# A change to a kernel

A Trainium2 kernel in raw Bass. Each change is traced through the code before it is run; then its result is given, and at the end why.

## The inputs

From the reference program:

~~~python
D_MODEL = 1024
BATCH = 1
SEQ = 256
DEPTH = 2
N_A = DEPTH // 2
N_B = DEPTH - N_A
M_HEADS = 4
M_DQK = 128
M_DV = D_MODEL // M_HEADS
M_CHUNK = 64
M_SPLITS = [M_HEADS * M_DQK, 2 * M_HEADS * M_DQK, 2 * M_HEADS * M_DQK + M_HEADS * M_DV,
            2 * M_HEADS * M_DQK + 2 * M_HEADS * M_DV, 2 * M_HEADS * M_DQK + 2 * M_HEADS * M_DV + M_HEADS]
M_IN = 2 * M_HEADS * M_DQK + 2 * M_HEADS * M_DV + 2 * M_HEADS
A_HEADS = 8
A_DH = D_MODEL // A_HEADS
ROT_DIM = A_DH // 4
ROPE_THETA = 500000.0
MOBA_BLOCK = 256
MOBA_TOPK = 3
Q_BLOCK = 128
D_FF = 2816
CONV_W = 3
EPS = 1e-6
D_CONV = 512
CONV_WIDTH = 31
N_HEADS = 8
D_HEAD_OUT = 64
D_ATTN = N_HEADS * D_HEAD_OUT
D_MIX = D_CONV + D_ATTN
Q_LORA = 256
KV_LORA = 128
N_IDX_HEADS = 8
D_IDX = 64
TOPK_MAX = 256
N_BUCKETS = 32
MAX_DISTANCE = 128
SPLIT_SIZES = (D_CONV, D_CONV, D_CONV, Q_LORA, KV_LORA, D_IDX, N_IDX_HEADS, D_ATTN)
D_IN_PROJ = sum(SPLIT_SIZES)
_drawn_inputs = setup_inputs
def setup_inputs(seed=0):
    out = dict(first_inputs(seed))
    for name, value in second_inputs(seed + 1).items():
        if name != "x":
            out[name + "_2"] = value
    return out
def setup_inputs(seed=0):
    import zlib
    import numpy as np
    out = dict(_drawn_inputs(seed))
    spreads = {}
    factors = {'kv_norm': 3.752,
     'k_norm': 4.663,
     'b_norm': 5.331,
     'b_q_norm': 4.8,
     'f_conv_b': 2.697,
     'conv_b_2': 3.037,
     'conv_ln_b_2': 4.277,
     'conv_ln_g_2': 2.87,
     'q_norm_g_2': 3.891,
     'kv_norm_g_2': 4.371,
     'g_post_2': 2.717}
    for name, (base, spread) in spreads.items():
        noise = np.random.default_rng([zlib.crc32(name.encode()), seed]).standard_normal(out[name].shape)
        drawn = base * np.exp(spread * noise) if base else spread * noise
        out[name] = __import__('jax').numpy.asarray(drawn.astype(out[name].dtype))
    for name, factor in factors.items():
        out[name] = (out[name] * factor).astype(out[name].dtype)
    return out
~~~

## The kernel

This version passes the check below. Parts that the changes do not touch are left out, as marked.

~~~python
from contextlib import ExitStack
import numpy as np
import concourse.bass as bass
from concourse import mybir
F32 = mybir.dt.float32
ALU = mybir.AluOpType
ACT = mybir.ActivationFunctionType
AX = mybir.AxisListType
P = 128
T = 256
TB = T // P
D = 1024
DC = D // P
EPS = 1e-6
M_HEADS, M_DQK, M_DV = 4, 128, 256
# ... lines 16 to 24 left out
KV_LORA = 128
TOPK = 64
IDX_ORDER = ((0, 2), (1, 3), (4, 6), (5, 7), (0, 2, 4, 6), (1, 3, 5, 7))
BUCKETS, MAX_DISTANCE = 32, 128
# ... lines 29 to 32 left out
DIAG = P + T
# ... lines 34 to 42 left out
NCOL = -(-_n // P) * P
# ... lines 44 to 50 left out
NTURN = NCOL // P
# ... lines 52 to 89 left out
    bucket = np.where(dist < exact, dist, np.minimum(large, BUCKETS - 1))
    put("bucket", (np.arange(BUCKETS)[:, None] == bucket[None, :]).astype(np.float32))
    return c
def model(nc, I, out):
    with ExitStack() as ctx:
# ... lines 95 to 97 left out
        def S(name):
            if name not in sems:
                sems[name] = ctx.enter_context(nc.semaphore(name))
            return sems[name]
        ring = sb("ring", [P, RING, 2048])
        fring = sb("fring", [P, 2, 3, 2048])
        work = sb("work", [P, 6 * 2048])
        hT = sb("hT", [P, DC, T])
        xg = sb("xg", [P, DC, T])
        sq = sb("sq", [P, DC, T])
        consts = sb("consts", [P, NCONST])
        cols = sb("cols", [P, NCOL])
        ones = sb("ones", [P, T])
        ms = sb("ms", [P, 2 * T])
        lny = sb("lny", [P, 2 * T])
        nwt = sb("nwt", [P, 2 * T])
        rstd = sb("rstd", [P, 2 * T])
        rcol = sb("rcol", [P, TB])
        sml = sb("sml", [P, 192])
        mod = sb("mod", [P, DEPTH, 24])
        cact = sb("cact", [P, 8])
        pb = [ctx.enter_context(nc.psum_tensor(f"bank{i}", [P, 512], F32)) for i in range(8)]
        def W(a, b):
            return work[:, a:b]
        def pc(name, w, at=0):
            a = CONST[name][0] + at
            return consts[:, a:a + w]
        def col(name, i):
            return cols[:, bass.ds(COLS[name][0] + i, 1)]
        def three(ap, n):
            return ap.rearrange("p (a b) -> p a b", a=n)
        ident = pc("ident", P)
        rbc = rstd[:, 0:T]
        rbc2 = rbc.unsqueeze(1).broadcast_to([P, 2, T])
        m_q, m_k = three(W(0, 1024), 4), three(W(1024, 2048), 4)
# ... lines 133 to 143 stand in the diff
        gain_row = nc.dram_tensor("gain_row", (1, D), F32)
        skewed = nc.dram_tensor("bias_skewed", (8, P * (3 * P + 1)), F32)
        pstage = three(W(0, NCOL), NTURN)
# ... lines 147 to 167 left out
        def spaced(at, step):
            return three(W(at, at + 2 * step), 2)[:, :, 0:P]
# ... lines 170 to 210 left out
        def cut(w, c, n=256):
# ... lines 212 to 231 left out
        def slot8(n):
            return slot(n).rearrange("p (k n) -> p k n", k=8)
# ... lines 234 to 259 left out
        ring_count, before = [], []
# ... lines 261 to 265 left out
        def arrived(eng, n):
            eng.wait_ge(S(f"ring{place(n)}"), ring_count[n])
        def product(eng, n):
            eng.wait_ge(S("product"), n + 1)
# ... lines 270 to 289 left out
        def _(sp):
            def load(n):
                if before[n] is not None:
                    product(sp, before[n])
                for dst, src in loads[n]:
                    sp.dma_start(dst, src).then_inc(S(f"ring{place(n)}"), 16)
            def load_up(f, i, par, first=False):
                up = I["f_w_up"][f].rearrange("(k p) n -> p k n", p=P)
                if not first:
                    sp.wait_ge(S("up_done"), FF_STEPS * f + i - 1)
                for j, c in enumerate((i * 256, D_FF + i * 256)):
                    sp.dma_start(fring[:, par, j, :].rearrange("p (k n) -> p k n", k=8),
                                 up[:, :, bass.ds(c, 256)]).then_inc(S(f"f_up{par}"), 16)
# ... lines 303 to 324 left out
            sp.dma_start(ident, I["consts"][:, 0:P]).then_inc(S("ident_in"), 16)
            sp.dma_start(a_norm_rows, I["a_norm"].rearrange("l (c p) -> (l c) p", p=P)).then_inc(S("a_in"), 16)
            first_w = cut(I["a_w_in"][0], 0)
            for m, sem in enumerate(("first_w", "x_in1", "x_in2", "ring0")):
                sp.dma_start(slot8(0)[:, 2 * m:2 * m + 2, :], first_w[:, 2 * m:2 * m + 2, :]).then_inc(S(sem), 16)
            for n in range(1, RING):
# ... lines 331 to 340 stand in the diff
            sp.dma_start(bass.AP(skewed, 0, [[row, P], [P * row, 8], [1, 3 * P]]),
                         bass.AP(scratch, 0, [[0, P], [3 * P, 8], [1, 3 * P]])).then_inc(S("bias_skewed"), 16)
            ffn_loads(0)
            sp.wait_ge(S("up_done"), FF_STEPS)
# ... lines 345 to 352 left out
            sp.wait_ge(S("up_done"), 2 * FF_STEPS)
# ... lines 354 to 385 left out
        def _(act):
            done = [0]
            def link(ins):
                done[0] = done[0] + 1
                ins.then_inc(S("act_step"), 1)
                return done[0]
            def after(n):
                act.wait_ge(S("act_step"), n)
# ... lines 394 to 408 left out
            def root(nn, sums_done, logs_done, bank, size, at=0):
                act.wait_ge(S("ss_done"), sums_done)
                if nn >= 1:
                    act.wait_ge(S("rstd_done"), nn)
                nc.scalar.activation(lny[:, at:at + T], bank, ACT.Ln, scale=1.0 / size, bias=sml[:, 180:181])\
                    .then_inc(S("ln_done"), 1)
                act.wait_ge(S("ln_done"), logs_done)
                guess(nn, lny[:, at:at + T], rstd[:, at:at + T])
# ... lines 417 to 433 left out
            for name, first, r, m in PIECES:
                src = I[name] if name in I else flat[name]
                if name in ("kv_norm", "k_norm"):
                    src = src.rearrange("(c p) -> c p", p=P)
                elif name == "conv_w_2":
                    src = src.rearrange("l j (c p) -> (l j c) p", p=P)
                elif name in I:
                    src = src.rearrange("l (c p) -> (l c) p", p=P)
                elif "conv_w" in name:
                    src = src.rearrange("j c p -> (j c) p")
                act.dma_start(pstage[r % P:r % P + m, r // P, :], src[first:first + m, :])\
                    .then_inc(S("param_in"), 16)
            act.dma_start(consts[:, P:NCONST], I["consts"][:, P:NCONST]).then_inc(S("const_in"), 16)
            act.wait_ge(S("preset"), 3)
            w = I["a_w_in"][0].rearrange("(k p) n -> p k n", p=P)
            act.dma_start(m_gw[:, :, 0:4], w[:, :, 3072:3076]).then_inc(S("gw_in"), 16)
            act.dma_start(m_gw[:, :, 32:36], w[:, :, 3076:3080]).then_inc(S("gw_in"), 16)
            act.dma_start(sml[0:4, 160:161], I["a_b_gates"][0, 0, :].unsqueeze(1)).then_inc(S("gw_in"), 16)
            act.dma_start(sml[32:36, 160:161], I["a_b_gates"][0, 1, :].unsqueeze(1)).then_inc(S("gw_in"), 16)
            act.dma_start(sml[0:BUCKETS, 161:169], I["rel_bias_2"]).then_inc(S("const_in"), 16)
            act.dma_start(sml[:, 64:96], I["k_norm"][0:ROT].partition_broadcast(P)).then_inc(S("gbc_in"), 16)
            act.dma_start(sml[:, 96:128], I["b_q_norm"][0, 0:ROT].partition_broadcast(P)).then_inc(S("gbc_in"), 16)
# ... lines 456 to 483 stand in the diff
            def decay(h):
# ... lines 485 to 521 stand in the diff
                    for v in range(2):
                        for c in range(2):
                            n = 22 * v + 2 * i + c
                            nc.scalar.activation(f_t[v][:, c, :], f_u[:, v, c, 0:T], ACT.Identity,
                                                 bias=col(f"f_conv_b{f}", n),
                                                 scale=col(f"f_conv_w{f}", n)).then_inc(S("tap0_done"), 1)
# ... lines 528 to 764 left out
        def _(pe):
# ... lines 766 to 776 left out
            def token(n, bank, x, x_ready=None):
                arrived(pe, n)
                for b in range(TB):
                    for k in range(DC):
                        if b == 0 and x_ready is not None:
                            x_ready(k)
                        last = mm(bank[:, T * b:T * (b + 1)], x[:, k, P * b:P * (b + 1)], slot8(n)[:, k, :],
                                  start=(k == 0), stop=(k == DC - 1))
                last.then_inc(S("product"), 1)
            def ss(n, bank, src=None):
                pe.wait_ge(S("sum_done"), n)
                mm(bank, ones[:, 0:P], sq[:, 0, :] if src is None else src, start=True, stop=True).then_inc(S("ss_done"), 1)
            def token_rstd(bank):
                for b in range(TB):
                    last = nc.tensor.transpose(bank[:, P * b:P * (b + 1)], rstd[:, P * b:P * (b + 1)], ident)
                last.then_inc(S("rcol_turned"), 1)
# ... lines 793 to 806 left out
            nc.tensor.transpose(pb[7][:, 0:8], a_norm_rows, ident[0:8, 0:8]).then_inc(S("a_norm_turned"), 1)
            turn_x(0)
            pe.wait_ge(S("first_w"), 16)
            for k in range(DC):
# ... lines 811 to 814 left out
                pe.wait_ge(S("xg_ready"), k + 1)
                for c in range(2):
                    last = mm(pb[0][:, T * c:T * (c + 1)], slot8(0)[:, k, P * c:P * (c + 1)], xg[:, k, :],
                              start=(k == 0 and c == 0), stop=(k == DC - 1), skip_group_check=True)
            last.then_inc(S("product"), 1)
# ... lines 820 to 872 stand in the diff
            def m_square_sum(h):
# ... lines 874 to 928 stand in the diff
            for m in range(1, 4):
                feat(12 + m, pb[m], m_y)
# ... lines 931 to 937 left out
            def ffn(f, nth):
                g0 = FF_STEPS * f
                def up_plain(g, par, turn, x_ready, between):
                    pe.wait_ge(S(f"f_up{par}"), 32 * turn)
                    for j in range(2):
                        w = fring[:, par, j, :].rearrange("p (k n) -> p k n", k=8)
                        for c in range(2):
                            for k in range(DC):
# ... lines 946 to 949 left out
                                last = mm(pb[6 + j][:, T * c:T * (c + 1)], w[:, k, P * c:P * (c + 1)],
# ... lines 951 to 957 stand in the diff
                            pe.wait_ge(S("u_ready"), g)
                        if first and c == 0:
                            pe.wait_ge(S("x_s_ready"), f + 1)
                        one, two = pb[4 + 2 * c], pb[5 + 2 * c]
                        for bank, at, w, x in ((one, 0, val[:, 0:4], x_s[:, 0:4, 0:P]),
                                               (one, 1, val[:, 4:8], x_s[:, 4:8, 0:P]),
                                               (one, 2, s_2[par], t_x[1]),
                                               (two, 0, s_1[par], t_x[0]),
                                               (two, 1, gate[:, 0:4], t_x[2]),
# ... lines 967 to 979 stand in the diff
                    w = fring[:, par, 2, :].rearrange("p (k n) -> p k n", k=2)
                    for k in range(2):
                        for m in range(DC):
                            last = mm(pb[m // 2][:, T * (m % 2):T * (m % 2 + 1)], w[:, k, P * m:P * (m + 1)],
                                      f_act[:, par, T * k:T * (k + 1)],
                                      start=(first and k == 0 and m % 2 == 0), stop=(end and k == 1),
                                      skip_group_check=True)
# ... lines 987 to 1322 left out
        def _(dve):
            v = nc.vector
            done = [0, 0]
            def link(ins):
                ins.then_inc(S("dve_step"), 1)
                done[1] += 1
                return done[0] + done[1]
            def after(n):
                dve.wait_ge(S("dve_step"), n)
            def then(ins):
                after(link(ins))
            def mean_square(logs_done, bank, dst, size):
                dve.wait_ge(S("ln_done"), logs_done)
                then(v.tensor_scalar(dst, bank, -0.5 / size, -0.5 * EPS, ALU.mult, ALU.add))
# ... lines 1337 to 1362 left out
            def s_forms(par, turn):
                dve.wait_ge(S(f"f_up{par}"), 32 * turn)
                val, gate = [fring[:, par, j, :].rearrange("p (k n) -> p k n", k=8) for j in range(2)]
                n = link(v.tensor_tensor(s_1[par], gate[:, 0:4], gate[:, 4:8], ALU.add))
                v.tensor_tensor(gate[:, 0:4], val[:, 0:4], gate[:, 0:4], ALU.subtract)
                after(n)
                n = link(v.tensor_tensor(s_2[par], s_1[par], val[:, 0:4], ALU.subtract))
                after(n)
                v.tensor_tensor(s_last[par], val[:, 4:8], s_2[par], ALU.subtract).then_inc(S("s_ready"), 1)
# ... lines 1372 to 1376 left out
            for m in range(4):
                dve.wait_ge(S("x_turned"), m + 1)
# ... lines 1379 to 1406 stand in the diff
            then(v.tensor_tensor_scan(B, ones[0:4, :], lf, 0.0, ALU.mult, ALU.add))
            then(v.tensor_tensor(c, rows[0:4, 0, :], B, ALU.subtract))
# ... lines 1409 to 1451 stand in the diff
            r0, r1 = rows[0:4, 0, :], rows[0:4, 1, :]
            then(v.tensor_copy(r0, pb[6][0:4, 0:T]))
# ... lines 1454 to 1456 left out
            then(v.tensor_tensor(r0, r1, r1, ALU.mult))
            then(v.tensor_tensor(r0, r0, pb[6][0:4, T:2 * T], ALU.mult))
# ... lines 1459 to 1494 stand in the diff
                    v.tensor_reduce(mod[:, l, 4 * m:4 * m + 4],
                                    pb[4 + m % 4][:, :].rearrange("p (c k) -> p c k", c=4), AX.X, ALU.add)\
# ... lines 1497 to 1502 left out
            def raw(l, m):
# ... lines 1504 to 1513 left out
            def ffn(f, nth, nn):
# ... lines 1515 to 1518 left out
                for c in range(DC):
                    ins = v.scalar_tensor_tensor(x_s[:, c, :], hT[:, c, :], col("f_norm", DC * f + c), rbc,
# ... lines 1521 to 1523 left out
                x11, x12, x21, x22 = x_s[:, 0:4, 0:P], x_s[:, 0:4, P:T], x_s[:, 4:8, 0:P], x_s[:, 4:8, P:T]
# ... lines 1525 to 1528 left out
                v.tensor_tensor(t_x[3], x21, t_x[1], ALU.subtract).then_inc(S("t_ready"), 1)
                def plain_out(g):
                    dve.wait_ge(S("up_done"), g + 1)
                    for q in range(2):
                        ins = v.tensor_tensor(f_u[:, q, :, 2:2 + T], three(pb[6 + q][:, :], 2), rbc2, ALU.mult)
                    ins.then_inc(S("u_ready"), 1)
                def products_out(g):
# ... lines 1536 to 1547 stand in the diff
                        then(v.tensor_tensor(f_u43[c], f_u2[c].unsqueeze(1).broadcast_to([P, 2, P]),
                                             three(two[:, 0:2 * P], 2), ALU.add))
                        v.tensor_tensor(spaced(at + P, 516 - P), f_u43[c], three(two[:, 2 * P:4 * P], 2), ALU.add)
                        ins = v.tensor_tensor(f_u[:, 1, c, 2 + P:2 + T], f_u43[c][:, 1, :], two[:, 0:P], ALU.add)
                    ins.then_inc(S("u_ready"), 1)
                def step(g, i, par, ada=None, plain=False, turn=None):
# ... lines 1554 to 1560 left out
                    for tap in (1, 2):
                        marks = [] if tap == 1 else marks
                        new = []
                        for q in (1, 0):
                            for c in range(2):
# ... lines 1566 to 1570 left out
                                ins = v.scalar_tensor_tensor(f_t[q][:, c, :], f_u[:, q, c, tap:tap + T],
# ... lines 1572 to 1635 left out
            v.tensor_copy(rcol[:, 1:2], pb[7][:, P:P + 1]).then_inc(S("rcol_done"), 1)
# ... lines 1637 to 1935 left out
~~~

## The check

Each version is built for the chip and then run in the instruction-level simulator with its race detector on. The run must end, and the outputs must be finite and agree with the reference within bounds. A version can fail by a data race, a semaphore race, a deadlock, NaN or inf, wrong values, a read of memory that it has not written, or a refusal by the build. The simulator fills memory that was never written with NaN and refuses most reads of bytes that still belong to an earlier tile.

## Change 1, to the kernel above

~~~diff
--- before.py
+++ after.py
@@ -133,11 +133,24 @@
         m_v = three(W(2048, 4096), TB)
         m_o = three(W(4096, 6144), DC)
         m_num = three(W(6144, 8192), DC)
+        m_oc = [W(4096 + 1024 * i, 5120 + 1024 * i).rearrange("p (j c t) -> p j c t", j=2, c=2) for i in range(2)]
         m_gw = W(8192, 8704).rearrange("p (k n) -> p k n", k=DC)
-        m_e = [W(8704 + 384 * i, 9088 + 384 * i) for i in range(2)]
+        m_e = [W(8704, 9088), W(9088, 9472), lny[:, 0:384], nwt[:, 0:384]]
         m_pt = [W(9472 + 384 * i, 9856 + 384 * i) for i in range(2)]
         m_y = three(W(0, 2048), DC)
-        M_O_BANK = (7, 7, 2, 3)
+        M_PAIRS = ((2, 3), (4, 5), (6, 7), (8, 9), (10, 11))
+        K_BANK = ((2, 3), (4, 5))
+        V_BANK = ((6, 4, 5, 0), (6, 2, 3, 7))
+        O_HALF_BANK = ((0, 1), (7, 4))
+        NUM_BANK = (4, 5, 2, 3)
+        SPREAD_BANK = (4, 5)
+        F_BANK = (5, 2)
+        K_RAW, V_RAW, O_RAW = (6144, 7168), 6144, (8192, 9216)
+        fr1 = fring[:, 1, :, :].rearrange("p a b -> p (a b)")
+        m_s1 = [fr1[:, 3072 * i:3072 * i + 1024].rearrange("p (k n) -> p k n", k=4) for i in range(2)]
+        m_s2 = [fr1[:, 3072 * i + 1024:3072 * i + 2048].rearrange("p (k n) -> p k n", k=4) for i in range(2)]
+        m_sl = [fr1[:, 3072 * i + 2048:3072 * i + 3072].rearrange("p (k n) -> p k n", k=4) for i in range(2)]
+        m_t = [fring[:, 0, 2, 512 * i:512 * i + 512].rearrange("p (k n) -> p k n", k=4) for i in range(4)]
         m_sqn = sq[:, 0:4, :]
         rows = W(9856, 11904)[0:36, :].rearrange("p (a t) -> p a t", a=8)
         scratch = nc.dram_tensor("bias_rows", (8, 3 * P), F32)
@@ -331,10 +344,14 @@
                 if n == 4:
                     sp.wait_ge(S("param_in"), 16 * len(PIECES))
                 load(n)
+            load_up(0, 0, 0, True)
+            for n in range(8, 16):
+                load(n)
+            product(sp, 11)
+            load_up(0, 1, 1, True)
             for i in (0, 1):
-                load_up(0, i, i, True)
                 load_down(0, i, i, True)
-            for n in range(8, 20):
+            for n in range(16, 20):
                 load(n)
             sp.wait_ge(S("rows_out"), 16)
             row = 3 * P + 1
@@ -456,28 +473,38 @@
             act.wait_ge(S("x_turned"), 4)
             act.wait_ge(S("h_ready"), 4)
             squares(0)
+            def first_out(u, dst, bank):
+                act.wait_ge(S("three_done"), u + 1)
+                nc.scalar.activation(dst, bank, ACT.Copy).then_inc(S("p1_out"), 1)
+            for c in range(2):
+                first_out(c, W(K_RAW[c] + 512, K_RAW[c] + 640), pb[K_BANK[c][0]][:, 0:P])
             act.wait_ge(S("params_turned"), 2)
-            nc.scalar.activation(cols[:, 0:512], pb[4][:, :], ACT.Copy).then_inc(S("cols_done"), 1)
-            nc.scalar.activation(cols[:, 512:NCOL], pb[5][:, 0:NCOL - 512], ACT.Copy)\
+            nc.scalar.activation(cols[:, 0:512], pb[6][:, :], ACT.Copy).then_inc(S("cols_done"), 1)
+            nc.scalar.activation(cols[:, 512:NCOL], pb[7][:, 0:NCOL - 512], ACT.Copy)\
                 .then_inc(S("cols_done"), 1)
-            root(0, 1, 1, pb[5][:, 0:T], D)
+            root(0, 1, 1, pb[7][:, 0:T], D)
             act.wait_ge(S("rowsT_done"), 1)
-            nc.scalar.activation(work[0:8, 11904:12160], pb[6][0:8, 0:T], ACT.Copy, scale=KV_LORA ** 0.5)\
+            nc.scalar.activation(work[0:8, 11904:12160], pb[3][0:8, 0:T], ACT.Copy, scale=KV_LORA ** 0.5)\
                 .then_inc(S("rows_done"), 1)
             act.wait_ge(S("rows_done"), 1)
             act.wait_ge(S("preset"), 4)
             act.dma_start(scratch.ap(), work[0:8, 11904:12288]).then_inc(S("rows_out"), 16)
+            def v_first_out(p):
+                if p == 1:
+                    act.wait_ge(S("m_raw"), 3)
+                first_out(2 + p, W(V_RAW + 1536, V_RAW + 1792), pb[V_BANK[p][0]][:, T * p:T * (p + 1)])
+            def v_scaled(p):
+                act.wait_ge(S("m_raw"), 3 + p)
+                act.wait_ge(S("rcol_done"), 1)
+                raw = W(V_RAW, V_RAW + 1024).rearrange("p (j b n) -> p j b n", j=2, b=TB)
+                for b in range(TB):
+                    nc.scalar.activation(three(m_v[:, b, 512 * p:512 * p + 512], 2), raw[:, :, b, :],
+                                         ACT.Copy, scale=rcol[:, b:b + 1]).then_inc(S("m_v_out"), 1)
+            v_first_out(0)
             act.wait_ge(S("fabs_done"), 1)
             after(link(nc.scalar.activation(rows[32:36, 2, :], rows[32:36, 1, :], ACT.Exp, scale=-1.0)))
             nc.scalar.activation(rows[32:36, 3, :], rows[32:36, 2, :], ACT.Ln, bias=1.0)\
                 .then_inc(S("fln_done"), 1)
-            for s in range(4):
-                product(act, 4 + s)
-                if s == 0:
-                    act.wait_ge(S("rcol_done"), 1)
-                for b in range(TB):
-                    nc.scalar.activation(m_v[:, b, 256 * s:256 * s + 256], pb[(6 + s) % 8][:, 256 * b:256 * b + 256],
-                                         ACT.Copy, scale=rcol[:, b:b + 1]).then_inc(S("m_v_out"), 1)
             act.wait_ge(S("m_rows_done"), 1)
             nc.scalar.activation(rows[0:4, 3, :], rows[0:4, 2, :], ACT.Exp, scale=-1.0)\
                 .then_inc(S("floor_done"), 1)
@@ -485,37 +512,48 @@
                 act.wait_ge(S("m_tmp"), h + 1)
                 if h == 0:
                     act.wait_ge(S("ccol_done"), 1)
-                e = m_e[h % 2]
+                e = m_e[h]
                 nc.scalar.activation(e[:, 0:T], e[:, 0:T], ACT.Exp, bias=sml[:, h:h + 1])\
                     .then_inc(S("m_exp"), 1)
                 nc.scalar.activation(e[:, T:DIAG], e[:, T:DIAG], ACT.Exp, bias=sml[:, 4 + h:5 + h])\
                     .then_inc(S("m_exp"), 1)
             def numer(h):
                 act.wait_ge(S("m_num_done"), h + 1)
-                bank = pb[h % 2][:, :].rearrange("p (a b) -> p a b", a=2)
+                bank = three(pb[NUM_BANK[h]][:, :], 2)
                 nc.scalar.activation(m_num[:, 2 * h:2 * h + 2, :], bank, ACT.Copy).then_inc(S("m_num_out"), 1)
                 if h >= 2:
                     act.wait_ge(S("m_sqs"), h - 1)
                 nc.scalar.activation(m_sqn[:, 2 * (h % 2):2 * (h % 2) + 2, :], bank, ACT.Square)\
                     .then_inc(S("m_num_out"), 1)
-            decay(0)
-            decay(1)
-            numer(0)
-            decay(2)
-            decay(3)
-            for h in range(1, 4):
+            v_scaled(0)
+            for h in range(4):
+                decay(h)
+            v_first_out(1)
+            v_scaled(1)
+            for h in range(4):
                 numer(h)
+            def o_first_out(u):
+                at = O_RAW[u % 2] + 512
+                first_out(4 + u, W(at, at + P), pb[O_HALF_BANK[u % 2][0]][:, 0:P])
+            def o_sigmoid(u):
+                act.wait_ge(S("m_o_scaled"), u + 1)
+                x = m_oc[u // 2][:, :, u % 2, :]
+                nc.scalar.activation(x, x, ACT.Sigmoid).then_inc(S("m_o_gate"), 1)
+            o_first_out(0)
+            o_first_out(1)
             root_of_ms(1, rows[0:4, 5, :], rows[0:4, 6, :], rows[0:4, 7, :])
             tables(SIGMOID)
-            for h in range(4):
-                act.wait_ge(S("m_o_scaled"), h + 1)
-                nc.scalar.activation(m_o[:, 2 * h:2 * h + 2, :], m_o[:, 2 * h:2 * h + 2, :], ACT.Sigmoid)\
-                    .then_inc(S("m_o_gate"), 1)
+            o_sigmoid(0)
+            o_sigmoid(1)
+            o_first_out(2)
+            o_sigmoid(2)
+            o_first_out(3)
+            o_sigmoid(3)
             def ffn(f):
                 def step(g, i, par, plain=False):
                     if not plain:
                         for c in range(2):
-                            act.wait_ge(S("up_three"), 2 * (g - 1 - f) + c + 1)
+                            act.wait_ge(S("three_done"), 8 + 2 * (g - 1 - f) + c + 1)
                             nc.scalar.activation(f_p1[c], pb[4 + 2 * c][:, 0:P], ACT.Copy).then_inc(S("p1_out"), 1)
                     act.wait_ge(S("u_ready"), g + 1)
                     act.wait_ge(S("act_ready"), g)
@@ -820,53 +858,79 @@
             pe.wait_ge(S("preset"), 2)
             pe.wait_ge(S("h_ready"), 4)
             feat(1, pb[1], xg)
-            feat(2, pb[2], xg)
+            x11, x12, x21, x22 = xg[:, 0:4, 0:P], xg[:, 0:4, P:T], xg[:, 4:8, 0:P], xg[:, 4:8, P:T]
+            def factors(p, i):
+                val, gate = [slot8(n) for n in M_PAIRS[p]]
+                return ((val[:, 0:4], x11), (val[:, 4:8], x21), (m_s2[p % 2], m_t[1]), (m_s1[p % 2], m_t[0]),
+                        (gate[:, 0:4], m_t[2]), (m_sl[p % 2], x22), (gate[:, 4:8], m_t[3]))[i]
+            def by_features(p, c, banks, which):
+                for i in which:
+                    w, x = factors(p, i)
+                    dst = pb[banks[0]][:, P * i:P * i + P] if i < 3 else pb[banks[1]][:, P * (i - 3):P * (i - 2)]
+                    for k in range(4):
+                        last = mm(dst, w[:, k, P * c:P * (c + 1)], x[:, k, :], start=(k == 0), stop=(k == 3))
+                return last
+            def by_tokens(p, i, dst):
+                w, x = factors(p, i)
+                for k in range(4):
+                    last = mm(dst, x[:, k, :], w[:, k, :], start=(k == 0), stop=(k == 3))
+                return last
+            def sums_ready(p):
+                pe.wait_ge(S("s_ready"), p + 1)
+                pe.wait_ge(S("t_ready"), 1)
+            arrived(pe, 2)
+            for c in range(2):
+                by_features(0, c, K_BANK[c], (0, 1))
+            sums_ready(0)
+            for c in range(2):
+                by_features(0, c, K_BANK[c], (2,)).then_inc(S("three_done"), 1)
+                last = by_features(0, c, K_BANK[c], (3, 4, 5, 6))
+                if c == 0:
+                    last.then_inc(S("seven_done"), 1)
+                else:
+                    last.then_inc(S("product"), 2)
             pe.wait_ge(S("param_in"), 16 * len(PIECES))
-            for bank, r0, r1 in ((pb[4], 0, 4), (pb[5], 4, NTURN)):
+            for bank, r0, r1 in ((pb[6], 0, 4), (pb[7], 4, NTURN)):
                 for r in range(r0, r1):
                     last = nc.tensor.transpose(bank[:, P * (r - r0):P * (r - r0 + 1)], pstage[:, r, :], ident)
                 last.then_inc(S("params_turned"), 1)
-            feat(3, pb[3], xg)
             pe.wait_ge(S("cols_done"), 2)
-            ss(1, pb[5][:, 0:T])
-            pe.wait_ge(S("const_in"), 32)
-            mm(pb[6][0:8, 0:3 * P], sml[0:BUCKETS, 161:169], pc("bucket", 3 * P)[0:BUCKETS, :],
-               start=True, stop=True).then_inc(S("rowsT_done"), 1)
             pe.wait_ge(S("gw_in"), 64)
             for k in range(DC):
-                last = mm(pb[4][0:64, 0:T], m_gw[:, k, :], xg[:, k, :], start=(k == 0), stop=(k == DC - 1))
+                o = 64 * (k % 2)
+                last = mm(pb[7][o:o + 64, T:2 * T], m_gw[:, k, :], xg[:, k, :], start=(k < 2), stop=(k >= DC - 2),
+                          skip_group_check=True)
             last.then_inc(S("m_gate_proj"), 1)
+            ss(1, pb[7][:, 0:T])
+            pe.wait_ge(S("const_in"), 32)
+            pe.wait_ge(S("m_raw"), 1)
+            mm(pb[3][0:8, 0:3 * P], sml[0:BUCKETS, 161:169], pc("bucket", 3 * P)[0:BUCKETS, :],
+               start=True, stop=True).then_inc(S("rowsT_done"), 1)
+            half = (slice(0, T), slice(T, 2 * T))
+            arrived(pe, 4)
+            first, second, third, fourth = [pb[i] for i in V_BANK[0]]
+            by_tokens(1, 0, first[:, half[0]])
+            pe.wait_ge(S("m_raw"), 2)
+            by_tokens(1, 1, second[:, half[0]])
+            sums_ready(1)
+            by_tokens(1, 2, second[:, half[1]]).then_inc(S("three_done"), 1)
+            by_tokens(1, 3, third[:, half[0]])
             pe.wait_ge(S("rstd_done"), 1)
-            token_rstd(pb[5])
-            pe.wait_ge(S("rows_done"), 1)
-            token(4, pb[6], xg)
-            token(5, pb[7], xg)
-            pe.wait_ge(S("m_q_out"), 2)
-            token(6, pb[0], xg)
-            token(7, pb[1], xg)
-            pe.wait_ge(S("m_rows_done"), 1)
-            pe.wait_ge(S("rcol_done"), 1)
-            for b in range(TB):
-                last = nc.tensor.transpose(pb[5][:, 4 * b:4 * b + 4], rows[0:4, 5, P * b:P * (b + 1)],
-                                           pc("ident", 4)[0:4, :])
-            last.then_inc(S("ccol_turned"), 1)
+            token_rstd(pb[2])
+            by_tokens(1, 4, third[:, half[1]])
+            pe.wait_ge(S("m_q_out"), 1)
+            by_tokens(1, 5, fourth[:, half[0]])
+            by_tokens(1, 6, fourth[:, half[1]]).then_inc(S("product"), 2)
             head_row = pc("head_row", 4 * P)[0:4, :]
-            def spread(h, row, sem):
-                last = mm(pb[4 + h // 2][:, T * (h % 2):T * (h % 2 + 1)], head_row[:, P * h:P * (h + 1)], row,
+            def spread(h, banks, row, sem):
+                last = mm(pb[banks[h // 2]][:, T * (h % 2):T * (h % 2 + 1)], head_row[:, P * h:P * (h + 1)], row,
                           start=True, stop=True)
                 if h % 2:
                     last.then_inc(S(sem), 1)
-            spread(0, rows[0:4, 6, :], "m_spread")
-            spread(1, rows[0:4, 6, :], "m_spread")
-            pe.wait_ge(S("ccol_done"), 1)
-            spread(2, rows[0:4, 6, :], "m_spread")
-            spread(3, rows[0:4, 6, :], "m_spread")
             def m_scores(h):
-                if h == 0:
-                    pe.wait_ge(S("m_k_out"), 2)
                 if h >= 2:
                     pe.wait_ge(S("m_p"), h - 1)
-                bank = pb[2 + h % 2]
+                bank = pb[h % 2]
                 mm(bank[:, 0:T], m_k[:, h, 0:P], m_q[:, h, :], start=True, stop=True)
                 mm(bank[:, T:DIAG], m_k[:, h, P:T], m_q[:, h, P:T], start=True, stop=True)\
                     .then_inc(S("m_scores"), 1)
@@ -874,55 +938,85 @@
                 pe.wait_ge(S("m_sqs"), h + 1)
                 mm(pb[6][0:4, T:2 * T], pc("head_col", 16)[:, 4 * h:4 * h + 4], m_sqn[:, 2 * (h % 2), :],
                    start=False, stop=(h == 3), skip_group_check=True).then_inc(S("m_sums"), 1)
+            arrived(pe, 6)
+            first, second, third, fourth = [pb[i] for i in V_BANK[1]]
+            pe.wait_ge(S("p1_out"), 3)
+            by_tokens(2, 0, first[:, half[1]])
+            pe.wait_ge(S("rcol_done"), 1)
+            by_tokens(2, 1, second[:, half[0]])
+            sums_ready(2)
+            by_tokens(2, 2, second[:, half[1]]).then_inc(S("three_done"), 1)
+            pe.wait_ge(S("rows_done"), 1)
+            by_tokens(2, 3, third[:, half[0]])
+            by_tokens(2, 4, third[:, half[1]])
+            pe.wait_ge(S("m_rows_done"), 1)
+            by_tokens(2, 5, fourth[:, half[0]])
+            pe.wait_ge(S("m_raw"), 3)
+            pe.wait_ge(S("p1_out"), 4)
+            for b in range(TB):
+                last = nc.tensor.transpose(pb[6][:, 4 * b:4 * b + 4], rows[0:4, 5, P * b:P * (b + 1)],
+                                           pc("ident", 4)[0:4, :])
+            last.then_inc(S("ccol_turned"), 1)
+            for h in range(M_HEADS):
+                spread(h, SPREAD_BANK, rows[0:4, 6, :], "m_spread")
+            pe.wait_ge(S("m_k_out"), 2)
             m_scores(0)
             m_scores(1)
+            by_tokens(2, 6, fourth[:, half[1]]).then_inc(S("product"), 2)
+            m_scores(2)
+            m_scores(3)
             for h in range(M_HEADS):
+                if h % 2 == 0:
+                    pe.wait_ge(S("m_v_out"), h + 2)
                 if h == 0:
-                    pe.wait_ge(S("m_v_out"), 8)
-                if h < 2:
-                    if h > 0:
-                        pe.wait_ge(S("m_o_scaled"), h)
-                    feat(8 + h, pb[M_O_BANK[h]], xg)
+                    pe.wait_ge(S("m_tmp"), 4)
                 pe.wait_ge(S("m_p"), h + 1)
                 pt = m_pt[h % 2]
                 sel = pc("head_col", 16)[:, 4 * h:4 * h + 4]
                 mm(pb[6][0:4, 0:T], sel, pt[:, 0:T], start=(h == 0), stop=False, skip_group_check=True)
                 mm(pb[6][0:4, P:T], sel, pt[:, T:DIAG], start=False, stop=(h == 3), skip_group_check=True)
-                if h >= 2:
-                    pe.wait_ge(S("m_num_out"), 2 * (h - 1))
+                bank = pb[NUM_BANK[h]]
                 for c in range(2):
                     o = T * c
                     at = M_DV * h + P * c
-                    mm(pb[h % 2][:, o:o + T], m_v[:, 0, at:at + P], pt[:, 0:T], start=True, stop=False)
-                    last = mm(pb[h % 2][:, o + P:o + T], m_v[:, 1, at:at + P], pt[:, T:DIAG],
+                    mm(bank[:, o:o + T], m_v[:, 0, at:at + P], pt[:, 0:T], start=True, stop=False)
+                    last = mm(bank[:, o + P:o + T], m_v[:, 1, at:at + P], pt[:, T:DIAG],
                               start=False, stop=True)
                 last.then_inc(S("m_num_done"), 1)
-                if h < 2:
-                    m_scores(h + 2)
                 if h >= 1:
                     m_square_sum(h - 1)
-            def gate_product(h, c, ks):
-                for k in ks:
-                    last = mm(pb[M_O_BANK[h]][:, T * c:T * (c + 1)], slot8(8 + h)[:, k, P * c:P * (c + 1)], xg[:, k, :],
-                              start=(k == 0), stop=(k == DC - 1))
-                return last
-            arrived(pe, 10)
-            gate_product(2, 0, range(DC))
-            m_square_sum(3)
-            gate_product(2, 1, range(DC)).then_inc(S("product"), 1)
-            arrived(pe, 11)
-            gate_product(3, 0, range(DC))
-            gate_product(3, 1, range(4))
+            def gate_half(u):
+                p, c = 3 + u // 2, u % 2
+                if u == 1:
+                    pe.wait_ge(S("m_num_out"), 2)
+                if u >= 2:
+                    pe.wait_ge(S("m_raw"), 3 + u)
+                if c == 0:
+                    arrived(pe, M_PAIRS[p][0])
+                by_features(p, c, O_HALF_BANK[c], (0, 1))
+                sums_ready(p)
+                by_features(p, c, O_HALF_BANK[c], (2,)).then_inc(S("three_done"), 1)
+                if u == 0:
+                    m_square_sum(3)
+                last = by_features(p, c, O_HALF_BANK[c], (3, 4, 5, 6))
+                if c == 0:
+                    last.then_inc(S("seven_done"), 1)
+                else:
+                    last.then_inc(S("product"), 2)
+            gate_half(0)
+            gate_half(1)
+            gate_half(2)
             pe.wait_ge(S("rstd_done"), 2)
-            for h in range(4):
-                spread(h, rows[0:4, 7, :], "f_spread")
-            gate_product(3, 1, range(4, DC)).then_inc(S("product"), 1)
             pe.wait_ge(S("m_num_out"), 8)
+            for h in range(M_HEADS):
+                spread(h, F_BANK, rows[0:4, 7, :], "f_spread")
+            gate_half(3)
             arrived(pe, 12)
-            for pair in range(4):
-                pe.wait_ge(S("m_y_done"), pair + 1)
+            pe.wait_ge(S("m_raw"), 7)
+            for i, pair in enumerate(((0, 1), (2, 3), (4, 6), (5, 7))):
+                pe.wait_ge(S("m_y_done"), i + 1)
                 for c in range(2):
-                    for k in (2 * pair, 2 * pair + 1):
+                    for k in pair:
                         last = mm(pb[0][:, T * c:T * (c + 1)], slot8(12)[:, k, P * c:P * (c + 1)], m_y[:, k, :],
                                   start=(k == 0 and c == 0), stop=(k == DC - 1), skip_group_check=True)
             last.then_inc(S("product"), 1)
@@ -951,7 +1045,7 @@
                                           xg[:, k, :], start=(k == 0), stop=(k == DC - 1))
                     last.then_inc(S("up_done"), 1)
                 def up(g, par, first=False):
-                    pe.wait_ge(S("s_ready"), g - f)
+                    pe.wait_ge(S("s_ready"), 5 + g - f)
                     val, gate = [fring[:, par, j, :].rearrange("p (k n) -> p k n", k=8) for j in range(2)]
                     for c in range(2):
                         if c == 1 or not first:
@@ -967,13 +1061,13 @@
                                                (two, 2, s_last[par], x_s[:, 4:8, P:T]),
                                                (two, 3, gate[:, 4:8], t_x[3])):
                             if first and c == 0 and x is t_x[1]:
-                                pe.wait_ge(S("t_ready"), f + 1)
+                                pe.wait_ge(S("t_ready"), f + 2)
                             for k in range(4):
                                 last = mm(bank[:, P * at:P * (at + 1)], w[:, k, P * c:P * (c + 1)], x[:, k, :],
                                           start=(k == 0), stop=(k == 3))
                             if bank is one and at == 2:
-                                last.then_inc(S("up_three"), 1)
-                        last.then_inc(S("up_chunk" if c == 0 else "up_done"), 1)
+                                last.then_inc(S("three_done"), 1)
+                        last.then_inc(S("seven_done" if c == 0 else "up_done"), 1)
                 def down(g, par, turn, first=False, end=False):
                     pe.wait_ge(S(f"f_down{par}"), 16 * turn)
                     pe.wait_ge(S("act_ready"), g + 1)
@@ -1379,28 +1473,87 @@
                 for c in range(2):
                     v.tensor_scalar(xg[:, 2 * m + c, :], pb[X_BANK[m]][:, T * c:T * c + T],
                                     a_norm_cols[:, 2 * m + c:2 * m + c + 1], None, ALU.mult).then_inc(S("xg_ready"), 1)
+            def m_sums_of(p):
+                val, gate = [slot8(n) for n in M_PAIRS[p]]
+                for n in M_PAIRS[p]:
+                    arrived(dve, n)
+                if p >= 2:
+                    product(dve, M_PAIRS[p - 2][1])
+                s1, s2, sl = m_s1[p % 2], m_s2[p % 2], m_sl[p % 2]
+                n = link(v.tensor_tensor(s1, gate[:, 0:4], gate[:, 4:8], ALU.add))
+                v.tensor_tensor(gate[:, 0:4], val[:, 0:4], gate[:, 0:4], ALU.subtract)
+                after(n)
+                n = link(v.tensor_tensor(s2, s1, val[:, 0:4], ALU.subtract))
+                after(n)
+                v.tensor_tensor(sl, val[:, 4:8], s2, ALU.subtract).then_inc(S("s_ready"), 1)
+            def halves_out(u, at, banks, all_done):
+                one, two = pb[banks[0]], pb[banks[1]]
+                p1, u2, u43 = W(at + 512, at + 640), W(at + 640, at + 768), three(W(at + 768, at + 1024), 2)
+                dve.wait_ge(S("p1_out"), u + 1)
+                n = link(v.tensor_tensor(spaced(at, 640), p1.unsqueeze(1).broadcast_to([P, 2, P]),
+                                         three(one[:, P:3 * P], 2), ALU.add))
+                all_done()
+                after(n)
+                then(v.tensor_tensor(u43, u2.unsqueeze(1).broadcast_to([P, 2, P]), three(two[:, 0:2 * P], 2), ALU.add))
+                v.tensor_tensor(three(W(at + P, at + 3 * P), 2), u43, three(two[:, 2 * P:4 * P], 2), ALU.add)
+                v.tensor_tensor(W(at + 3 * P, at + 4 * P), u43[:, 1, :], two[:, 0:P], ALU.add)\
+                    .then_inc(S("m_raw"), 1)
+            def k_out(c):
+                halves_out(c, K_RAW[c], K_BANK[c],
+                           (lambda: dve.wait_ge(S("seven_done"), 1)) if c == 0 else (lambda: product(dve, 3)))
+            def v_out(p):
+                first, second, third, fourth = [pb[i] for i in V_BANK[p]]
+                at = V_RAW
+                p1, u2, u43 = W(at + 1536, at + 1792), W(at + 1792, at + 2048), three(W(at + 1024, at + 1536), 2)
+                dve.wait_ge(S("p1_out"), 3 + p)
+                if p == 1:
+                    dve.wait_ge(S("m_v_out"), 2)
+                n = link(v.tensor_tensor(three(W(at, at + 2 * 1792), 2)[:, :, 0:T],
+                                         p1.unsqueeze(1).broadcast_to([P, 2, T]), three(second[:, :], 2), ALU.add))
+                product(dve, M_PAIRS[1 + p][1])
+                after(n)
+                then(v.tensor_tensor(u43, u2.unsqueeze(1).broadcast_to([P, 2, T]), three(third[:, :], 2), ALU.add))
+                v.tensor_tensor(three(W(at + T, at + 3 * T), 2), u43, three(fourth[:, :], 2), ALU.add)
+                v.tensor_tensor(W(at + 3 * T, at + 4 * T), u43[:, 1, :], third[:, 0:T], ALU.add)\
+                    .then_inc(S("m_raw"), 1)
+            x11, x12, x21, x22 = xg[:, 0:4, 0:P], xg[:, 0:4, P:T], xg[:, 4:8, 0:P], xg[:, 4:8, P:T]
+            dve.wait_ge(S("xg_ready"), DC)
+            n = link(v.tensor_tensor(m_t[0], x12, x11, ALU.subtract))
+            v.tensor_tensor(m_t[2], x22, x12, ALU.subtract)
+            after(n)
+            then(v.tensor_tensor(m_t[1], x22, m_t[0], ALU.subtract))
+            v.tensor_tensor(m_t[3], x21, m_t[1], ALU.subtract).then_inc(S("t_ready"), 1)
+            m_sums_of(0)
             residual_norm(0)
+            k_out(0)
+            m_sums_of(1)
+            k_out(1)
             dve.wait_ge(S("cols_done"), 2)
             then(v.tensor_copy(sml[:, 128:129], cols[:, COLS["k_norm"][0]:COLS["k_norm"][0] + 1]))
             then(v.tensor_copy(sml[:, 129:130], cols[:, COLS["b_q_norm"][0]:COLS["b_q_norm"][0] + 1]))
             v.memset(sml[0:ROT, 128:130], 1.0).then_inc(S("ada_free"), 2)
-            mean_square(1, pb[5][:, 0:T], ms[:, 0:T], D)
+            mean_square(1, pb[7][:, 0:T], ms[:, 0:T], D)
             newton(0, ms[:, 0:T], rbc, nwt[:, 0:T])
-            for m in range(4):
+            for m in range(2):
                 product(dve, m)
-                dst = (m_q, m_k)[m // 2][:, 2 * (m % 2):2 * (m % 2) + 2, :]
-                v.scalar_tensor_tensor(dst, three(pb[m][:, :], 2), M_DQK ** -0.5 if m < 2 else 1.0, rbc2,
-                                       ALU.mult, ALU.mult).then_inc(S("m_q_out" if m < 2 else "m_k_out"), 1)
+                v.scalar_tensor_tensor(m_q[:, 2 * m:2 * m + 2, :], three(pb[m][:, :], 2), M_DQK ** -0.5, rbc2,
+                                       ALU.mult, ALU.mult).then_inc(S("m_q_out"), 1)
+            m_sums_of(2)
+            dve.wait_ge(S("rcol_turned"), 1)
+            v.tensor_copy(rcol[:, 0:1], pb[2][:, 0:1])
+            v.tensor_copy(rcol[:, 1:2], pb[2][:, P:P + 1]).then_inc(S("rcol_done"), 1)
+            for c in range(2):
+                dve.wait_ge(S("m_raw"), c + 1)
+                v.tensor_tensor(W(1024, 2048).rearrange("p (j c t) -> p j c t", j=2, c=2)[:, :, c, :],
+                                three(W(K_RAW[c], K_RAW[c] + 512), 2), rbc2, ALU.mult).then_inc(S("m_k_out"), 1)
             dve.wait_ge(S("m_gate_proj"), 1)
             for a in (0, 32):
-                r = rows[a:a + 4, 0, :]
-                then(v.tensor_tensor(r, pb[4][a:a + 4, 0:T], rstd[a:a + 4, 0:T], ALU.mult))
-                then(v.tensor_scalar(r, r, sml[a:a + 4, 160:161], None, ALU.add))
+                r, odd = rows[a:a + 4, 0, :], rows[a:a + 4, 7, :]
+                v.tensor_tensor(r, pb[7][a:a + 4, T:2 * T], rstd[a:a + 4, 0:T], ALU.mult)
+                then(v.tensor_tensor(odd, pb[7][64 + a:68 + a, T:2 * T], rstd[64 + a:68 + a, 0:T], ALU.mult))
+                then(v.scalar_tensor_tensor(r, odd, sml[a:a + 4, 160:161], r, ALU.add, ALU.add))
             f = rows[32:36, 0, :]
             v.scalar_tensor_tensor(rows[32:36, 1, :], f, -1.0, f, ALU.mult, ALU.max).then_inc(S("fabs_done"), 1)
-            dve.wait_ge(S("rcol_turned"), 1)
-            v.tensor_copy(rcol[:, 0:1], pb[5][:, 0:1])
-            v.tensor_copy(rcol[:, 1:2], pb[5][:, P:P + 1]).then_inc(S("rcol_done"), 1)
             dve.wait_ge(S("fln_done"), 1)
             lf, B, c, M = rows[0:4, 1, :], rows[0:4, 4, :], rows[0:4, 5, :], rows[0:4, 6, :]
             then(v.scalar_tensor_tensor(lf, f, 0.0, rows[32:36, 3, :], ALU.min, ALU.subtract))
@@ -1409,43 +1562,44 @@
             then(v.tensor_tensor_scan(M, c, c, 0.0, ALU.max, ALU.max))
             then(v.tensor_tensor(rows[0:4, 2, :], B, M, ALU.add))
             v.tensor_scalar(M, M, -1.0, None, ALU.mult).then_inc(S("m_rows_done"), 1)
+            v_out(0)
             dve.wait_ge(S("ccol_turned"), 1)
-            v.tensor_copy(sml[:, 0:8], pb[5][:, 0:8]).then_inc(S("ccol_done"), 1)
+            v.tensor_copy(sml[:, 0:8], pb[6][:, 0:8]).then_inc(S("ccol_done"), 1)
             def m_decay(h):
                 dve.wait_ge(S("m_spread"), h // 2 + 1)
-                if h >= 2:
-                    dve.wait_ge(S("m_p"), h - 1)
-                src = pb[4 + h // 2][:, T * (h % 2):T * (h % 2 + 1)]
-                e = m_e[h % 2]
+                src = pb[SPREAD_BANK[h // 2]][:, T * (h % 2):T * (h % 2 + 1)]
+                e = m_e[h]
                 v.tensor_tensor(e[:, 0:T], src, pc("mask_st", T), ALU.add)
                 v.tensor_tensor(e[:, T:DIAG], src[:, P:T], pc("mask_st", P), ALU.add).then_inc(S("m_tmp"), 1)
-            def m_output_gate(h):
-                product(dve, 8 + h)
-                v.tensor_tensor(m_o[:, 2 * h:2 * h + 2, :], three(pb[M_O_BANK[h]][:, :], 2), rbc2, ALU.mult)\
-                    .then_inc(S("m_o_scaled"), 1)
-            m_decay(0)
-            m_decay(1)
             def m_probs(h):
                 dve.wait_ge(S("m_exp"), 2 * h + 2)
                 dve.wait_ge(S("m_scores"), h + 1)
                 if h >= 2:
                     dve.wait_ge(S("m_num_done"), h - 1)
-                v.tensor_tensor(m_pt[h % 2], pb[2 + h % 2][:, 0:DIAG], m_e[h % 2], ALU.mult)\
+                v.tensor_tensor(m_pt[h % 2], pb[h % 2][:, 0:DIAG], m_e[h], ALU.mult)\
                     .then_inc(S("m_p"), 1)
             def m_squares(h):
                 dve.wait_ge(S("m_num_out"), 2 * h + 2)
                 x = m_sqn[:, 2 * (h % 2):2 * (h % 2) + 2, :]
                 v.tensor_tensor(x[:, 0, :], x[:, 0, :], x[:, 1, :], ALU.add).then_inc(S("m_sqs"), 1)
+            def o_out(u):
+                at = O_RAW[u % 2]
+                halves_out(4 + u, at, O_HALF_BANK[u % 2],
+                           (lambda: dve.wait_ge(S("seven_done"), 2 + u // 2)) if u % 2 == 0
+                           else (lambda: product(dve, 9 + u - 1)))
+                dve.wait_ge(S("m_raw"), 5 + u)
+                v.tensor_tensor(m_oc[u // 2][:, :, u % 2, :], three(W(at, at + 512), 2), rbc2, ALU.mult)\
+                    .then_inc(S("m_o_scaled"), 1)
+            for h in range(M_HEADS):
+                m_decay(h)
             m_probs(0)
-            m_decay(2)
             m_probs(1)
-            m_output_gate(0)
-            m_squares(0)
-            m_decay(3)
+            m_sums_of(3)
+            v_out(1)
             m_probs(2)
-            m_output_gate(1)
+            m_sums_of(4)
             m_probs(3)
-            for h in range(1, 4):
+            for h in range(4):
                 m_squares(h)
             dve.wait_ge(S("m_sums"), 4)
             dve.wait_ge(S("floor_done"), 1)
@@ -1459,36 +1613,37 @@
             v.tensor_scalar(rows[0:4, 5, :], r0, 1.0 / M_DV, EPS, ALU.mult, ALU.add).then_inc(S("ms_done"), 1)
             a, y, t = rows[0:4, 5, :], rows[0:4, 7, :], rows[0:4, 2, :]
             dve.wait_ge(S("ms_done"), 1)
-            m_output_gate(2)
+            o_out(0)
             dve.wait_ge(S("guess_done"), 2)
             then(v.tensor_scalar(a, a, -0.5, None, ALU.mult))
             newton(1, a, y, t, by=r1)
+            o_out(1)
             def m_scaled(h):
                 dve.wait_ge(S("f_spread"), h // 2 + 1)
                 dve.wait_ge(S("m_num_out"), 8)
                 x = m_num[:, 2 * h:2 * h + 2, :]
-                src = pb[4 + h // 2][:, T * (h % 2):T * (h % 2 + 1)].unsqueeze(1).broadcast_to([P, 2, T])
+                src = pb[F_BANK[h // 2]][:, T * (h % 2):T * (h % 2 + 1)].unsqueeze(1).broadcast_to([P, 2, T])
                 return link(v.tensor_tensor(x, x, src, ALU.mult))
-            def m_gated(h, scaled):
+            def m_gated(chunks, scaled, gates):
                 after(scaled)
-                dve.wait_ge(S("m_o_gate"), h + 1)
-                for c in (2 * h, 2 * h + 1):
+                dve.wait_ge(S("m_o_gate"), gates)
+                for c in chunks:
                     ins = v.scalar_tensor_tensor(m_y[:, c, :], m_num[:, c, :], col("a_h_norm", c), m_o[:, c, :],
                                                  ALU.mult, ALU.mult)
                 ins.then_inc(S("m_y_done"), 1)
-            first, second = m_scaled(0), m_scaled(1)
-            m_gated(0, first)
-            third = m_scaled(2)
-            m_gated(1, second)
-            fourth = m_scaled(3)
-            m_gated(2, third)
-            m_output_gate(3)
-            m_gated(3, fourth)
-            s_forms(1, 1)
+            scaled = [m_scaled(h) for h in range(M_HEADS)]
+            m_gated((0, 1), scaled[0], 2)
+            o_out(2)
+            m_gated((2, 3), scaled[1], 2)
+            m_gated((4, 6), scaled[3], 3)
+            o_out(3)
+            m_gated((5, 7), scaled[3], 4)
             for m in range(4):
                 product(dve, 12 + m)
                 add_pair(m, pb[m])
                 gained(1, xg, "f_norm", "xg_ready", pairs=[m])
+                if m == 0:
+                    s_forms(1, 1)
             def modulation(l, m0, m1):
                 for m in range(m0, m1):
                     dve.wait_ge(S("ada_turned"), 6 * l + m + 1)
@@ -1536,12 +1691,12 @@
                     for c in range(2):
                         one, two = pb[4 + 2 * c], pb[5 + 2 * c]
                         at = 8192 + 258 * c + 2
-                        dve.wait_ge(S("p1_out"), 2 * (g - 1 - f) + c + 1)
+                        dve.wait_ge(S("p1_out"), 8 + 2 * (g - 1 - f) + c + 1)
                         n = link(v.tensor_tensor(spaced(at, f_quads[c] - at),
                                                  f_p1[c].unsqueeze(1).broadcast_to([P, 2, P]),
                                                  three(one[:, P:3 * P], 2), ALU.add))
                         if c == 0:
-                            dve.wait_ge(S("up_chunk"), g - f)
+                            dve.wait_ge(S("seven_done"), 3 + g - f)
                         else:
                             dve.wait_ge(S("up_done"), g + 1)
                         after(n)
~~~

### Trace

1. The diff, hunk by hunk.
- Names: `m_oc`, four `m_e` buffers (two of them on `lny` and `nwt`), `M_PAIRS`, bank tables, raw areas in `work` at 6144..8192 and 8192..10240, sums in `fring` par 1, and `m_t` in `fring[:, 0, 2]`.
- SP: `load_up(0, 1, 1)` and the downs move behind `product(sp, 11)`, ring loads 8..15 go earlier.
- ACT: `first_out` on `three_done`/`p1_out`; cols from banks 6/7; rows from bank 3; `v_first_out`, `v_scaled`, four `decay`, `numer`, `o_first_out`, `o_sigmoid`.
- PE: seven-product forms for k, v and o; the gate projection in two column halves of bank 7; new orders for spreads, scores and numerators.
- FFN: `s_ready`, `t_ready`, `three_done`, `seven_done`, `p1_out` get offsets.
- DVE: `m_sums_of`, `halves_out`, `v_out`, `o_out`, four `m_decay`, and a new gating order.

2. Do the seven products give the right block product? With val as row 1 and gate as row 2: s1 = A21+A22, `gate[:, 0:4]` = A11-A21, s2 = s1-A11, sl = A12-s2. `m_t` = x12-x11, x22-t0, x22-x12, x21-t1. The output at +P is U2 + s1·t0 + sl·x22, the next is U2 + (A11-A21)·t2 + A22·t3, and the last adds s1·t0. These are C12, C21 and C22, and t3 already carries the sign. The algebra is sound. For v, the `(j b n)` view of raw matches C11, C12, C21, C22 at 256 columns each.

3. Do the counters shared with the FFN still fit? `three_done` and `p1_out` are planned as 2 for k, 2 for v and 4 for o, which is 8, and the FFN offset is 8. `seven_done` is 1 (k) + 2 (o, u = 0 and 2), so `3 + g - f` fits. `s_ready` gets 5 from `m_sums_of`, and `5 + g - f` at g=1, f=0 asks for 6, which `s_forms(1, 1)` gives. `t_ready` is shifted by one. For f=1 and g=12 the wait is 16, against 5+10+1. The totals agree.

4. `product`: q gives 2, k gives 2 (4), v 6 and 8, o 10 and 12. `product(sp, 11)` asks for 12, after the last reader of `m_s*` and `m_t`. The later write of `fring[:, 1]` and `fring[:, 0, 2]` is ordered.

5. Banks of k and the params. K uses (2,3) and (4,5); params now go to 6 and 7. Bank 3 is rewritten by the bucket product after `m_raw` 1, and `k_out(0)` increments that after its reads of banks 2 and 3. Bank 4 for v pair 0 is written after `pe.wait_ge(S("m_raw"), 2)`. Bank 2 gets `token_rstd` after the same wait. Bank 0 is taken after `m_q_out` 1. Which banks `X_BANK` holds is left out. No printed line shows a collision.

6. The k raw area against v: `first_out(2, W(7680, 7936), ...)` overwrites p1 and u2 of K unit 1 (7680..7936). `v_first_out(0)` has no wait on `m_raw`, so can it come too early? It waits on `three_done` 3, and PE makes that only after waiting `m_raw` 2, whose last DVE op follows the reads of p1 and u2. Ordered. The k results at 6144 and 7168 are consumed by DVE into `m_k` before `v_out(0)` writes there, with `then` waits between on the same queue.

7. Gate projection. Even k go to partitions 0..63 of bank 7, odd to 64..127, with `start=(k < 2)`. The Trainium skill's page on PSUM says a first matmul clears bits in the bank for the quadrants it writes, so the k=1 start does not touch the k=0 half. `ss(1, pb[7][:, 0:T])` starts afterwards, when the gate group is complete; data is kept. DVE adds the two halves and the bias. Fine.

8. Now ACT, PE and DVE are run together around v pair 0. PE: products 0..6 of pair 1, `rstd_done` 1 between, `product` reaches 6. ACT: `v_first_out(0)` gives `p1_out` 3; `fabs_done`, `fln_done`, then `m_rows_done` and `floor_done`. DVE: gate rows, `fln_done`, scan, `m_rows_done`, then `v_out(0)`, which waits `p1_out` 3 and product 6 and gives `m_raw` 3. All of these can be met.

9. PE next: `pe.wait_ge(S("p1_out"), 3)`, `by_tokens(2, 0, ...)`, `rcol_done`, `sums_ready(2)` (s_ready 3, from `m_sums_of(2)`, behind product 4), `three_done` 4, `rows_done`, third bank, `m_rows_done`, fourth bank half 0. Then PE stands at
`pe.wait_ge(S("m_raw"), 3)` (met) and
`pe.wait_ge(S("p1_out"), 4)`,
before the transposes that give `ccol_turned` and before every `spread(h, SPREAD_BANK, ...)`.

10. Who gives `p1_out` its fourth increment? K gives 1 and 2, `v_first_out(0)` gives 3, and `v_first_out(1)` calls `first_out(3, ...)`, which gives 4. The ACT order is printed:
`v_scaled(0)`
`for h in range(4): decay(h)`
`v_first_out(1)`.
So ACT must pass four `decay` calls before increment 4. `v_scaled(0)` passes with `m_raw` 3 and `rcol_done` 1.

11. Can `decay(0)` pass? It starts with `act.wait_ge(S("m_tmp"), h + 1)`, that is `m_tmp` 1, and for h=0 also `ccol_done` 1. `m_tmp` is incremented only in `m_decay`. DVE after `v_out(0)` stands at `dve.wait_ge(S("ccol_turned"), 1)`, and `m_decay(0)` then waits `m_spread` 1. Both come from PE behind the wait of step 9.

12. Is there another source? `first_out(4 + u, ...)` and the FFN copies also increment `p1_out`, but they lie later on ACT's own stream. Nothing is left out between the definition of `decay` and these calls: the two hunks join at `def decay(h):`. The DVE stream from `m_rows_done` to `m_decay` is printed too. The waits sit on sequential instruction streams, so ACT cannot reach `v_first_out(1)` past `decay(0)`.

13. The cycle: PE waits for `p1_out` 4 (value 3) → ACT waits for `m_tmp` 1 (value 0) → DVE waits for `ccol_turned` 1 (value 0) → PE. The wait guards a real hazard, since ACT's read of `pb[6][:, T:2T]` shares bank 6 with the transposes. It cannot be met in this order.

14. Remaining places, briefly. `m_e[2]` and `m_e[3]` on `lny` and `nwt` follow the first root and Newton pass. O raw at 8192..10240 overlaps `m_gw`, `m_e` and `m_pt`, all beyond the stop. The SP stream would wait for product 7 and is only a victim.

15. Weighing: no printed access before the stop is unordered, and the three-engine cycle holds on every schedule, with values fixed at 3, 0 and 0. The forecast is a hang in the mLSTM layer, before the first decay exponential.

Verdict before the run: it deadlocks (chance of passing: 3 in 100).

### Result

The version deadlocked.

~~~text
DeadlockException: Deadlock detected!
simulate(): machine quiescent with 49 timeline(s) still parked — deadlock:
  core 0 I-1827: parked on SemWait { wait: SyncWait { sync_type: semaphore, id: 145, ant_name: Some("p1_out"), wait_mode: sem_ge_imm, wait_value: Some(4), wait_reg: None }, receive_overhead_ns: 29 }
  core 0 I-4447: parked on SemWait { wait: SyncWait { sync_type: semaphore, id: 227, ant_name: Some("ccol_turned"), wait_mode: sem_ge_imm, wait_value: Some(1), wait_reg: None }, receive_overhead_ns: 7 }
[cut]
~~~

## Trying a fix

Step 13's cycle: I-1827 is PE's wait for `p1_out` 4, I-4447 DVE's for `ccol_turned` 1; the message is cut before ACT's wait. Increment 4 must precede `decay(0)`. Moving `v_first_out(1)` there keeps PE's bank 6 guard, which dropping the wait would lose.

~~~diff
--- before.py
+++ after.py
@@ -527,7 +527,7 @@
                     .then_inc(S("m_num_out"), 1)
             v_scaled(0)
+            v_first_out(1)
             for h in range(4):
                 decay(h)
-            v_first_out(1)
             v_scaled(1)
             for h in range(4):
~~~

`v_first_out(1)` needs only `m_raw` 3 and `three_done` 4, both given before PE stops at `p1_out` 4, and `m_raw` 3 also frees the p1 columns 7680 to 7936. No count changes, and `v_scaled(1)` still follows the decays. The risk is a fault in the score, gate or FFN parts that never ran; their printed waits and overlaps on `rows` and `m_pt` appear ordered, so a pass is likely. Chance of passing: 84 in 100.

The patched version failed with a data race.

~~~text
RaceCondition: Single-core race (core 0)
WRITE(work) without proper synchronization with prior op READ(work) which is Activation instruction #69, but this WRITE is only synchronized with Activation instructions through #64.
Prior Instruction I-550 : ACT Activation wait:S[rcol_done]>=1 out=[dt.float32@work_set+2560:[[12288, 128], [1, 512]]] in=[dt.float32@work_set+6144:[[12288, 128], [512, 2], [1, 256]], 0, dt.float32@rcol_set:[[2, 128], [1, 1]], 0] func=ActivationFunctionType.Copy  update:S[m_v_out]++1
Current Instruction I-553 : ACT Activation wait:S[m_num_done]>=1 out=[dt.float32@work_set+6144:[[12288, 128], [1, 512]]] in=[dt.float32@bank4_set:[[512, 128], [1, 512]], 0, 1, 0] func=ActivationFunctionType.Copy  update:S[m_num_out]++1
~~~

### A second try, on top of the first

The first fault is gone: the decays run and `m_num_done` 1 arrives. A race it hid now shows. I-550 is `v_scaled(1)` at b=0: output column 2560 is 2048 + 512, and it reads raw from 6144. I-553 is the copy in `numer(0)`, writing `m_num` at 6144 to 6656. ACT issues both, and the `m_num_done` 1 behind I-553 rests only on PE's `m_v_out` 2, from `v_scaled(0)`, so its order reaches instruction #64, not read #69. The change set this off by laying V raw at `V_RAW` 6144, under `m_num`. Both reads of `v_scaled(1)` must finish before `numer` writes; they cover 6144 to 7168, which `numer(0)` and `numer(1)` overwrite. One wait for `m_v_out` 4 before the loop covers both; moving the raw area would need free columns.

~~~diff
--- before.py
+++ after.py
@@ -531,4 +531,5 @@
                 decay(h)
             v_scaled(1)
+            act.wait_ge(S("m_v_out"), 4)
             for h in range(4):
                 numer(h)
~~~

The four `m_v_out` increments come from ACT instructions already issued before the wait, so it can always be met and orders both reads before the writes to `m_num`. It adds no increment and no cycle. The remaining risk is another same-engine or cross-engine reuse later on, chiefly the O raw areas over `m_pt` and `rows`, or left-out FFN places. The printed chains there appear to cover it. Chance of passing: 82 in 100.

The patched version passed the check.

The last run confirms that both faults are gone in the simulator; the patched version was not run on a chip. Neither edit was tested alone in a passing run. The patch cures both, and gives up issuing `numer(0)` while `v_scaled(1)` is unfinished. The wait could also stand inside `numer`.

"rests only on PE's `m_v_out` 2" is false: `m_scores(3)` waits for `m_p` 2, which follows `m_exp` 4, the second exponential of `decay(1)`.

## Why change 1 failed

The rule for the deadlock comes from the code: each engine runs its own stream in order and a wait blocks what follows. Before the change no wait for `p1_out` stood in front of the transposes, which went to bank 5 behind `m_rows_done` and `rcol_done`. The Trainium skill's page on debugging hangs lists unsatisfiable semaphore waits as a cause, so a chip would hang too (not run).

The rule for the second fault comes from the race report: being issued later on the same engine did not order the write of `m_num` after the earlier read of those columns. A wait or an explicit drain that covers the reader's completion has to stand between them, directly or through the waits of another engine. The race was reported by the simulator; it was not shown on a chip. Before the change ACT scaled V straight out of PSUM, so no V raw area lay under `m_num`, and PE also waited for `m_v_out` 8 before the first numerator.

The trace in hindsight. Steps 9 to 13 decided it, and they hold. Step 1's "two column halves of bank 7" is false: both parts of the gate projection go to columns `T:2 * T`, on partitions 0 to 63 and 64 to 127, as step 7 says. Step 3's count for f=1 holds: the wait `5 + g - f` at g=12 is 5+12-1 = 16, against 5+10+1. It takes `FF_STEPS` as `D_FF` 2816 over 256 = 11 and the first step of each FFN as the plain one; those lines are left out, but the older waits `g - f` and `2 * (g - 1 - f) + c + 1` fit that reading. Step 5 left `X_BANK` open, and the passing run reports no fault there. The deadlock message prints only two of the 49 parked timelines, so ACT's wait on `m_tmp` is read from the printed code; the first try, which moved only the call that gives `p1_out` 4, got past the deadlock. Step 14 lists overlaps beyond the stop for the O raw areas but not V raw under `m_num`, where the race of the first try lay; the patched version orders it.

To carry over. When a change puts a new wait into one engine's stream, find the call that gives that exact count and list every wait ahead of it on its own engine, following each back to see whether it needs something behind the new wait. Then check what lies beyond the stop: where a new area shares columns with an older one, look for a wait that orders the last read before the next write, direct or through another engine, even when one engine issues both.
